# A change to a kernel

A Trainium2 kernel in raw Bass. Each change is traced through the code before it is run; then its result is given, and at the end why.

## The inputs

From the reference program:

~~~python
D_MODEL = 1024
BATCH = 1
SEQ = 256
DEPTH = 2
HEAD_DIM = 64
MOBA_HEADS = 8
SB_HEADS = 8
MOBA_WIDTH = MOBA_HEADS * HEAD_DIM
SB_WIDTH = SB_HEADS * HEAD_DIM
ATTN_IN = 3 * (MOBA_WIDTH + SB_WIDTH)
ATTN_OUT = MOBA_WIDTH + SB_WIDTH
MOBA_BLOCK = 256
MOBA_TOPK = 3
MOBA_Q_CHUNK = 32
SB_Q_BLOCK = 128
ROPE_THETA = 500000.0
ROPE_DIMS = HEAD_DIM // 4
GDN_HEADS = 8
GDN_HEAD_DIM = 128
GDN_WIDTH = GDN_HEADS * GDN_HEAD_DIM
GDN_IN = 4 * GDN_WIDTH + 2 * GDN_HEADS
GDN_CONV = 4
GDN_CHUNK = 64
FFN_HIDDEN = -(-8 * D_MODEL // (3 * 256)) * 256
N_EVEN = (DEPTH + 1) // 2
N_ODD = DEPTH // 2
EPS = 1e-6
CTX_LEN = 256
GRID_W = 64
D_FF = 2816
N_MOD = 9
D_MIX = 1024
F_GROUPS = 4
F_GROUP_DIM = 64
F_W = F_GROUPS * F_GROUP_DIM
CONV_HEADS = 4
CONV_HEAD_DIM = 64
CONV_W = CONV_HEADS * CONV_HEAD_DIM
CONV_K = 3
MLA_HEADS = 8
QK_NOPE = 64
QK_ROPE = 32
V_DIM = 64
Q_LORA = 384
KV_LORA = 256
MLA_OUT = MLA_HEADS * V_DIM
ROPE_BASE = 10000.0
AXIS_ROPE = QK_ROPE // 2
Q_BLOCK = 128
def setup_inputs(seed=0):
    out = dict(first_inputs(seed))
    for name, value in second_inputs(seed + 1).items():
        if name != "x":
            out[name + "_2"] = value
    return out
def setup_inputs(seed=0):
    import zlib
    import numpy as np
    out = dict(_drawn_inputs(seed))
    spreads = {}
    factors = {'norm_mix_g': 2.749,
     'gdn_norm_g': 4.95,
     'ctx_2': 3.817,
     'ffn1_norm_2': 8.0,
     'mix_norm_2': 5.676,
     'q_norm_2': 38.927,
     'kv_norm_2': 41.057,
     'ffn2_norm_2': 42.153,
     'final_norm_2': 8.129}
    for name, (base, spread) in spreads.items():
        noise = np.random.default_rng([zlib.crc32(name.encode()), seed]).standard_normal(out[name].shape)
        drawn = base * np.exp(spread * noise) if base else spread * noise
        out[name] = jnp.asarray(drawn.astype(out[name].dtype))
    for name, factor in factors.items():
        out[name] = (out[name] * factor).astype(out[name].dtype)
    return out
~~~

## The kernel

This version passes the check below. Parts that the changes do not touch are left out, as marked.

~~~python
from contextlib import ExitStack
import numpy as np
import concourse.bass as bass
from concourse import mybir
F32 = mybir.dt.float32
F32R = mybir.dt.float32r
I32 = mybir.dt.int32
ACT = mybir.ActivationFunctionType
ALU = mybir.AluOpType
AX_X = mybir.AxisListType.X
P = 128
D = 1024
KD = D // P
T = 256
NT = T // P
FFN = 2816
EPS = 1e-6
NEG = -1e30
HEADS = 8
DH = 64
SCALE = DH ** -0.5
GD = 128
MLA_QK = 96
MLA_SCALE = float(MLA_QK) ** -0.5
F_DIM = 64
ROPE_THETA = 500000.0
MOD1, MOD2 = 6, 9
RING = 4
AHEAD = 3
BODY = 4
X_BANKS = (1, 2, 3, 6)
FIRST_UNITS = 4
FIRST = 8
HALF = 512
ADA_A, ADA_B, NORM_BANK = 4, 5, 7
FFN_PARTS = ((0, 8), (8, 8), (16, 6))
# ... lines 37 to 96 left out
VECTOR_TILES = (
# ... lines 98 to 102 left out
def vector_columns():
    at = {}
    for n, rows in enumerate(VECTOR_TILES):
        col = n * P
        for name, count in rows:
            at[name] = col
            col += count
    return at
class Linear:
    def __init__(self, kind, weight, kt, n, tokens, row0=0, offsets=None, stride=BODY * P, loads=None, ada=None, **more):
        self.kind, self.weight, self.kt, self.n, self.tokens = kind, weight, kt, n, tokens
        self.row0, self.offsets, self.stride, self.loads, self.ada = row0, offsets, stride, loads, ada
        self.bodies = n // BODY
        self.more = more
        if loads is None and offsets is None:
            self.offsets = [k * P for k in range(BODY)]
    def pieces(self, j, b=None):
        if self.loads is not None:
            return self.loads[j]
        if b is None:
            b, j = j // BODY, j % BODY
        return [(0, b * self.stride + self.offsets[j], P)]
    def columns(self, j):
        return P if self.loads is None else max(a + n for a, _, n in self.loads[j])
def plan():
    st = [("setup",), ("modulation", "first", 0, FIRST_UNITS)]
    def ffn(w_in, w_out, layer, tokens, norm, hosts):
        for n, (f0, nf) in enumerate(FFN_PARTS):
            cols = [f0 * P, FFN + f0 * P, (f0 + 1) * P, FFN + (f0 + 1) * P]
            st.append(Linear("swiglu", (w_in, layer), KD, 2 * nf, tokens, offsets=cols, stride=2 * P, ada=hosts[2 * n]))
            st.append(Linear("residual", (w_out, layer), nf, KD, tokens, row0=f0 * P, source="a", gate=norm,
                             last=n == len(FFN_PARTS) - 1, first=n == 0, ada=hosts[2 * n + 1]))
# ... lines 135 to 172 left out
NORMS = {"mix": ("first", "norm_mix_g", 0, 1.0), "ffn": ("first", "norm_ffn_g", 3, 1.0),
# ... lines 174 to 236 left out
def build(nc, dram, out, stages):
# ... lines 238 to 240 left out
    with ExitStack() as stack:
        def sb(name, shape, dt=F32):
            return stack.enter_context(nc.sbuf_tensor(name, shape, dt))
        def sem(name):
            return stack.enter_context(nc.semaphore(name))
        SLOT = KD * P
# ... lines 247 to 267 left out
        def at(name, kib, shape, dt=F32):
            offset = (base + 63) // 64 * 64 + int(kib * 1024)
            size = int(np.prod(shape[1:])) * 4
            assert offset + size <= limit, (name, offset + size - limit)
            return nc.alloc_sbuf_tensor_at(name, shape, dt, offset=offset)
# ... lines 273 to 326 left out
        ps = stack.enter_context(nc.psum_tensor("ps", [P, 8, 2 * T], F32))
        def const(name, k=None):
            a, n = const_at[name]
            return consts[:, a:a + n] if k is None else consts[:, a + k * T:a + (k + 1) * T]
# ... lines 331 to 368 left out
        def event(name):
            if name not in done:
                done[name] = sem(name)
            return done[name]
        count = {}
        def fires(eng, name, ins, n=1):
            ins.then_inc(event(name), n)
            count[name] = count.get(name, 0) + n
            return count[name]
        def w_rows(lin):
            name, layer = lin.weight
            r = dram[name][layer][lin.row0:lin.row0 + lin.kt * P, :]
            return r.rearrange("(k p) n -> p k n", p=P)
        def streams(tokens):
            return range(tokens // T)
        def cols(c):
            return slice(c * T, (c + 1) * T)
        def over_bodies(eng, lin, turns, emit, first=0):
            if turns - first >= 2:
                with eng.Fori(first, turns) as b:
                    emit(b)
            else:
                for b in range(first, turns):
                    emit(b)
        steps = {"act": [act_chain, 0], "dve": [dve_chain, 0], "pool": [pool_chain, 0]}
        def link(eng, ins, who):
            steps[who][1] += 1
            ins.then_inc(steps[who][0], 1)
            eng.wait_ge(*steps[who])
        def spread(a, n):
            return a.unsqueeze(1).to_broadcast([P, n, a.shape[-1]])
        def tiles_before(st):
            i = next(n for n, s in enumerate(stages) if s is st)
            return sum(s.n for s in stages[:i] if isinstance(s, Linear))
        def units_before(st):
            n = 0
            for s in stages:
                if s is st:
                    return n
                if isinstance(s, Linear):
                    n += s.ada[2] if s.ada else 0
                elif s[0] == "modulation":
                    n += s[3]
        def carries(lin):
            i = next(n for n, s in enumerate(stages) if s is lin)
            return bool(lin.ada) and lin.ada[2] == lin.bodies and i + 1 < len(stages) and isinstance(stages[i + 1], Linear)
        def carried(lin):
            i = next(n for n, s in enumerate(stages) if s is lin)
            return stages[i - 1] if isinstance(stages[i - 1], Linear) and carries(stages[i - 1]) else None
        def blk(j, n=1):
            return proj[:, j * T:(j + n) * T]
        def rows_of(u):
            r = (u % 2) * DH
            q = u // 2 if u < 8 else 12 + (u - 8) // 2
            return slice(r, r + DH), q, q + 4
        def attention_tensor(pe, st):
            mm, tr = nc.tensor.matmul, nc.tensor.transpose
            pe.wait_ge(s_evac, tiles_before(st))
            pe.wait_ge(s_mod, units_before(st))
            pe.wait_ge(s_rope, 2)
            for j in range(4):
                mm(ps[:, j, :], const("swap"), blk(2 * j, 2), start=True, stop=True).then_inc(event("rotated"), 1)
            for m in range(4):
                for i in range(2):
                    v = (8 if m < 2 else 20) + 2 * (m % 2) + i
                    for t in range(NT):
                        last = tr(ps[:, 4 + m, (2 * i + t) * P:(2 * i + t + 1) * P], proj[:, v * T + t * P:v * T + (t + 1) * P], ident)
                last.then_inc(event("values_turned"), 1)
            def scores(u):
                r, q, k = rows_of(u)
                q, k = blk(q), blk(k)
                bank = ps[:, u % 2, :]
                if u < 2:
                    pe.wait_ge(event("roped"), 8)
                else:
                    pe.wait_ge(event("scores_scaled"), u - 1)
                if u < 8:
                    mm(bank[:, 0:P], q[r, 0:P], k[r, 0:P], start=True, stop=True)
                    last = mm(bank[:, P:3 * P], q[r, P:T], k[r, :], start=True, stop=True)
                else:
                    mm(bank[:, 0:T], k[r, 0:P], q[r, :], start=True, stop=True)
                    last = mm(bank[:, T:3 * P], k[r, P:T], q[r, P:T], start=True, stop=True)
                last.then_inc(event("scores"), 1)
            def middle(u):
                bank = ps[:, 2 + u % 2, :]
                p = pr[:, u % 2]
                pe.wait_ge(event("probs"), u + 1)
                if u >= 2:
                    pe.wait_ge(event("weights_out"), u - 1)
                if u < 8:
                    for n in range(3):
                        last = tr(bank[:, n * P:(n + 1) * P], p[:, n * P:(n + 1) * P], ident)
                else:
                    mm(bank[:, 0:T], const("from"), p[:, 0:T], start=True, stop=False)
                    mm(bank[:, P:T], ones, p[:, T:3 * P], start=False, stop=True)
                    last = mm(bank[:, T:3 * P], const("from"), p[:, T:3 * P], start=True, stop=True)
                last.then_inc(event("middle"), 1)
            def values(u):
                pe.wait_ge(event("weights_out"), u + 1)
                if u == 0:
                    pe.wait_ge(event("v_tok_written"), 4)
                if u % 2 == 0 and u >= 4:
                    pe.wait_ge(s_h, st[1] + u // 2 - 1)
                r = slice((u % 2) * DH, (u % 2 + 1) * DH)
                bank = ps[r, 4 + (u // 2) % 2, :]
                w = pt[:, u % 2]
                mm(bank[:, 0:T], v_tok[:, 0, u * DH:(u + 1) * DH], w[:, 0:T], start=True, stop=False)
                last = mm(bank[:, P:T], v_tok[:, 1, u * DH:(u + 1) * DH], w[:, T:3 * P], start=False, stop=True)
                if u % 2:
                    last.then_inc(event("pair_attended"), 1)
            scores(0)
            for i in range(18):
                if i + 1 < 16:
                    scores(i + 1)
                if 1 <= i < 17:
                    middle(i - 1)
                if i >= 2:
                    values(i - 2)
        def attention_scalar(act, st):
            for m in range(4):
                act.wait_ge(event("values_turned"), m + 1)
                dst = v_tok[:, :, 2 * m * P:(2 * m + 2) * P].rearrange("p t (i n) -> p i t n", i=2)
                nc.scalar.copy(dst, ps[:, 4 + m, :].rearrange("p (i t n) -> p i t n", i=2, t=NT)).then_inc(event("v_tok_written"), 1)
            def exps(u):
                act.wait_ge(event("scores_scaled"), u + 1)
                s, p = sc[:, u % 2], pr[:, u % 2]
                if u < 8:
                    nc.scalar.activation(p[:, 0:P], s[:, 0:P], ACT.Exp, bias=stat[:, u, 2:3], accum_out=stat[:, u, 4:5])
                    nc.scalar.activation(p[:, P:3 * P], s[:, P:3 * P], ACT.Exp, bias=stat[:, u, 3:4],
                                         accum_out=stat[:, u, 5:6]).then_inc(event("exps"), 1)
                else:
                    link(act, nc.scalar.activation(p, s, ACT.Abs), "act")
                    link(act, nc.scalar.activation(p, p, ACT.Exp, scale=-1.0), "act")
                    nc.scalar.activation(p, p, ACT.Ln, bias=1.0).then_inc(event("exps"), 1)
            def out_weights(u):
                if u < 8:
                    act.wait_ge(event("middle"), u + 1)
                    nc.scalar.copy(pt[:, u % 2], ps[:, 2 + u % 2, 0:3 * P]).then_inc(event("weights_out"), 1)
                else:
                    act.wait_ge(event("log_weights"), u - 7)
                    nc.scalar.activation(pt[:, u % 2], scn[:, u % 2], ACT.Exp).then_inc(event("weights_out"), 1)
            for i in range(18):
                if i < 16:
                    exps(i)
                if 1 <= i < 17:
                    out_weights(i - 1)
                if i >= 3 and i % 2:
                    b = (i - 3) // 2
                    act.wait_ge(event("pair_attended"), b + 1)
                    nc.scalar.copy(h_hi[:, b, 0:T], ps[:, 4 + b % 2, 0:T]).then_inc(event("att_hi"), 1)
        def attention_vector(dve, st):
            V = nc.vector
            for j in range(8):
                dve.wait_ge(event("rotated"), j // 2 + 1)
                link(dve, V.tensor_tensor(rot[:, j % 2], ps[:, j // 2, (j % 2) * T:(j % 2 + 1) * T], rope[:, 1, :], ALU.mult), "dve")
                dve.wait_ge(event("rope_cos_part"), j + 1)
                V.tensor_tensor(blk(j), blk(j), rot[:, j % 2], ALU.add).then_inc(event("roped"), 1)
            def front(u):
                dve.wait_ge(event("scores"), u + 1)
                if u >= 2:
                    dve.wait_ge(event("probs"), u - 1)
                s, bank = sc[:, u % 2], ps[:, u % 2, 0:3 * P]
                if u < 8:
                    link(dve, V.scalar_tensor_tensor(out=s, in0=bank, scalar=SCALE, in1=const("causal"), op0=ALU.mult, op1=ALU.add), "dve")
                    V.tensor_reduce(stat[:, u, 0:1], s[:, 0:P], AX_X, ALU.max)
                    link(dve, V.tensor_reduce(stat[:, u, 1:2], s[:, P:3 * P], AX_X, ALU.max), "dve")
                    V.tensor_scalar(stat[:, u, 2:4], stat[:, u, 0:2], -1.0, None, ALU.mult).then_inc(event("scores_scaled"), 1)
                else:
                    V.tensor_scalar(s, bank, SCALE, None, ALU.mult).then_inc(event("scores_scaled"), 1)
            def probabilities(u):
                dve.wait_ge(event("exps"), u + 1)
                s, p = sc[:, u % 2], pr[:, u % 2]
                if u < 8:
                    link(dve, V.reciprocal(stat[:, u, 6:8], stat[:, u, 4:6]), "dve")
                    V.tensor_scalar(p[:, 0:P], p[:, 0:P], stat[:, u, 6:7], None, ALU.mult)
                    V.tensor_scalar(p[:, P:3 * P], p[:, P:3 * P], stat[:, u, 7:8], None, ALU.mult).then_inc(event("probs"), 1)
                else:
                    link(dve, V.scalar_tensor_tensor(out=p, in0=s, scalar=0.0, in1=p, op0=ALU.max, op1=ALU.add), "dve")
                    V.tensor_tensor(p, p, const("valid"), ALU.mult).then_inc(event("probs"), 1)
            def log_weights(u):
                dve.wait_ge(event("middle"), u + 1)
                dve.wait_ge(event("sb_masked"), u - 7)
                V.tensor_tensor(scn[:, u % 2], scn[:, u % 2], ps[:, 2 + u % 2, 0:3 * P], ALU.subtract).then_inc(event("log_weights"), 1)
            for i in range(18):
                if i < 16:
                    front(i)
                if 1 <= i < 17:
                    probabilities(i - 1)
                    if i - 1 >= 8:
                        log_weights(i - 1)
                if i >= 3 and i % 2:
                    b = (i - 3) // 2
                    dve.wait_ge(event("att_hi"), b + 1)
                    V.tensor_tensor(h_lo[:, b, 0:T], ps[:, 4 + b % 2, 0:T], h_hi[:, b, 0:T].bitcast(F32), ALU.subtract).then_inc(s_h, 1)
        def attention_gpsimd(pool, st):
            pool.wait_ge(s_rope, 2)
            for j in range(8):
                pool.wait_ge(event("rotated"), j // 2 + 1)
                nc.gpsimd.tensor_tensor(blk(j), blk(j), rope[:, 0, :], ALU.mult).then_inc(event("rope_cos_part"), 1)
            for u in range(8, 16):
                pool.wait_ge(event("scores_scaled"), u + 1)
                if u >= 10:
                    pool.wait_ge(event("weights_out"), u - 1)
                nc.gpsimd.tensor_tensor(scn[:, u % 2], sc[:, u % 2], const("invalid"), ALU.add).then_inc(event("sb_masked"), 1)
        GROUPS = 4
        def head_t(kind, h, c=None):
            b = blk(8 * kind + h)
            return b if c is None else b[:, c * P:(c + 1) * P]
        def delta_tensor(pe, st):
            mm, tr = nc.tensor.matmul, nc.tensor.transpose
            pe.wait_ge(s_silu, delta_silus(st))
            pe.wait_ge(s_mod, units_before(st))
            for t in range(NT):
                last = tr(ps[:, 0, t * P:(t + 1) * P], proj[:, 32 * T + t * P:32 * T + (t + 1) * P], ident)
            last.then_inc(event("ab_turned"), 1)
            for j in range(8):
                pe.wait_ge(event("qk_squared"), j + 1)
                if j >= 2:
                    pe.wait_ge(event("qk_logs"), j - 1)
                mm(ps[:, 2 + j % 2, :], ones, sq[:, j % 2], start=True, stop=True).then_inc(event("qk_sums"), 1)
            pe.wait_ge(event("g_ready"), 1)
            mm(ps[:, 1, 0:16], const("upto"), gates[:, 6].rearrange("p c h -> p (c h)"), start=True, stop=True)
            mm(ps[:, 1, 16:32], ones, gates[:, 6].rearrange("p c h -> p (c h)"), start=True, stop=True).then_inc(event("g_summed"), 1)
            pe.wait_ge(event("gate_exps"), 1)
            pe.wait_ge(event("qk_normed"), 8)
            def prepare(gr):
                pe.wait_ge(event("gate_rows_in"), gr + 1)
                if gr:
                    pe.wait_ge(event("group_prepared"), gr)
                mm(ps[:, 0, :], ones, d_a[:].rearrange("p m n -> p (m n)"), start=True, stop=True)
                mm(ps[:, 1, :], ones, d_b[:].rearrange("p m n -> p (m n)"), start=True, stop=True)
                for m in range(4):
                    h, c = 2 * gr + m // 2, m % 2
                    mm(ps[:, 2, m * P:(m + 1) * P], head_t(1, h, c), head_t(1, h, c), start=True, stop=True)
                    last = mm(ps[:, 3, m * P:(m + 1) * P], head_t(1, h, c), head_t(0, h, c), start=True, stop=True)
                last.then_inc(event("group_products"), 1)
            def merge(G, level, s):
                n = (G * 7 + level) * 2 + s
                pe.wait_ge(event("merge_masked"), n + 1)
                if level == 0:
                    pe.wait_ge(event("group_prepared"), 2 * G + 2)
                else:
                    pe.wait_ge(event("merged"), n - 1)
                for m in range(4):
                    last = mm(ps[:, s, m * P:(m + 1) * P], inv_m[:, s, m], inv_x[:, s, m], start=True, stop=True)
                last.then_inc(event("merge_bx"), 1)
            def merge2(G, level, s):
                n = (G * 7 + level) * 2 + s
                pe.wait_ge(event("merge_bx_copied"), n + 1)
                for m in range(4):
                    if level < 6:
                        mm(ps[:, 2 + s, m * P:(m + 1) * P], inv_y[:, s, m], inv_t[:, s, m], start=True, stop=True)
                for m in range(4):
                    last = mm(ps[:, 4 + s, m * P:(m + 1) * P], inv_t[:, s, m], inv_y[:, s, m], start=True, stop=True)
                last.then_inc(event("merge_xbx"), 1)
            def turn(gr, s):
                pe.wait_ge(event("merged"), 14 * (gr // 2) + 14)
                if s == 0 and gr:
                    pe.wait_ge(s_h, st[1] + 2 * gr)
                for m in range(4):
                    tr(ps[:, 4 * s, m * P:(m + 1) * P], head_t(2, 2 * gr + m // 2, m % 2), ident)
                for i in range(2):
                    last = tr(ps[:, 4 * s + 1, i * P:(i + 1) * P], head_t(1, 2 * gr + i, 0), ident)
                last.then_inc(event("kv_turned"), 1)
            def first_values(gr, s):
                pe.wait_ge(event("first_rhs"), gr + 1)
                for i in range(2):
                    last = mm(ps[:, 4 * s + 1, i * P:(i + 1) * P], inv_y[:, s, 2 * i], r_in[:, s, i], start=True, stop=True)
                last.then_inc(event("first_values"), 1)
            def new_state(gr, s):
                pe.wait_ge(event("first_values_copied"), gr + 1)
                for i in range(2):
                    last = mm(ps[:, 4 * s + 2, i * P:(i + 1) * P], kn[:, s, i], v_new[:, s, 2 * i], start=True, stop=True)
                last.then_inc(event("state_made"), 1)
            def keys_by_state(gr, s):
                pe.wait_ge(event("state_copied"), gr + 1)
                for i in range(2):
                    last = mm(ps[:, 4 * s + 2, i * P:(i + 1) * P], head_t(1, 2 * gr + i, 1), state[:, s, i], start=True, stop=True)
                last.then_inc(event("k_state"), 1)
            def second_values(gr, s):
                pe.wait_ge(event("second_rhs"), gr + 1)
                for i in range(2):
                    last = mm(ps[:, 4 * s + 3, i * P:(i + 1) * P], inv_y[:, s, 2 * i + 1], r_in[:, s, i], start=True, stop=True)
                last.then_inc(event("second_values"), 1)
            def outputs(gr, s):
                pe.wait_ge(event("second_values_copied"), gr + 1)
                for i in range(2):
                    o = ps[:, 4 * s, i * T:(i + 1) * T]
                    mm(o[:, 0:P], v_new[:, s, 2 * i], att_t[:, s, 2 * i], start=True, stop=True)
                    mm(o[:, P:T], v_new[:, s, 2 * i + 1], att_t[:, s, 2 * i + 1], start=True, stop=False)
                    last = mm(o[:, P:T], state[:, s, i], q_g[:, s, i], start=False, stop=True)
                last.then_inc(event("delta_out"), 1)
            def output_sums(gr, s):
                pe.wait_ge(event("delta_squared"), gr + 1)
                mm(ps[:, 4 * s + 1, :], ones, o_sq[:, s], start=True, stop=True).then_inc(event("delta_sums"), 1)
            for G in range(2):
                prepare(2 * G)
                prepare(2 * G + 1)
                for level in range(7):
                    for s in range(2):
                        merge(G, level, s)
                    for s in range(2):
                        merge2(G, level, s)
                for step in (turn, first_values, new_state, keys_by_state, second_values, outputs, output_sums):
                    for s in range(2):
                        step(2 * G + s, s)
        def delta_silus(st):
            i = next(n for n, s in enumerate(stages) if s is st)
            return stages[i - 1].silu0 + stages[i - 1].n
        def delta_scalar(act, st):
            A = nc.scalar.activation
            act.wait_ge(s_silu, delta_silus(st))
            act.wait_ge(event("ab_copied"), 1)
            A(gates[:, 3], gates[:, 1], ACT.Sigmoid).then_inc(event("beta_ready"), 1)
            link(act, A(gates[:, 2], gates[:, 0], ACT.Abs), "act")
            link(act, A(gates[:, 2], gates[:, 2], ACT.Exp, scale=-1.0), "act")
            A(gates[:, 4, 0], heads_c[:, 0], ACT.Exp)
            A(gates[:, 2], gates[:, 2], ACT.Ln, bias=1.0).then_inc(event("gate_logs"), 1)
            for j in range(8):
                if j >= 2:
                    act.wait_ge(event("qk_sums"), j - 1)
                A(sq[:, j % 2], blk(2 * j, 2), ACT.Square).then_inc(event("qk_squared"), 1)
                if j >= 1:
                    qk_log(act, j - 1)
            qk_log(act, 7)
# ... lines 694 to 724 left out
        def rstd_of(s):
            return o_r[:, 2 * s:2 * s + 2].rearrange("p a n -> p (a n)")
        def qk_log(act, j):
            act.wait_ge(event("qk_sums"), j + 1)
            nc.scalar.activation(qk_r[:, j], ps[:, 2 + j % 2, :], ACT.Ln, bias=const("eps")).then_inc(event("qk_logs"), 1)
        def delta_vector(dve, st):
            V = nc.vector
# ... lines 732 to 778 left out
            def merged(G, level, s):
                n = (G * 7 + level) * 2 + s
                dve.wait_ge(event("merge_xbx"), n + 1)
                if level < 6:
                    V.tensor_tensor(inv_x[:, s], inv_x[:, s], ps[:, 2 + s, :].rearrange("p (m n) -> p m n", m=4), ALU.subtract)
                V.tensor_tensor(inv_y[:, s], inv_y[:, s], ps[:, 4 + s, :].rearrange("p (m n) -> p m n", m=4), ALU.subtract).then_inc(event("merged"), 1)
            def first_rhs(gr, s):
                dve.wait_ge(event("kv_turned"), gr + 1)
                link(dve, V.tensor_copy(vn[:, s], ps[:, 4 * s, :].rearrange("p (m n) -> p m n", m=4)), "dve")
                for i in range(2):
                    h = 2 * gr + i
                    V.tensor_scalar(kn[:, s, i], ps[:, 4 * s + 1, i * P:(i + 1) * P], gates[:, 2, 0, h:h + 1], None, ALU.mult)
                    last = V.tensor_scalar(r_in[:, s, i], vn[:, s, 2 * i], gates[:, 3, 0, h:h + 1], None, ALU.mult)
                last.then_inc(event("first_rhs"), 1)
            two = lambda n: ps[:, n, 0:T].rearrange("p (m n) -> p m n", m=2)
            def new_values(s):
                return v_new[:, s].rearrange("p (i c) n -> p i c n", i=2)
            def first_copied(gr, s):
                dve.wait_ge(event("first_values"), gr + 1)
                V.tensor_copy(new_values(s)[:, :, 0], two(4 * s + 1)).then_inc(event("first_values_copied"), 1)
            def state_copied(gr, s):
                dve.wait_ge(event("state_made"), gr + 1)
                V.tensor_copy(state[:, s], two(4 * s + 2)).then_inc(event("state_copied"), 1)
# ... lines 802 to 812 left out
            def second_copied(gr, s):
                dve.wait_ge(event("second_values"), gr + 1)
                V.tensor_copy(new_values(s)[:, :, 1], two(4 * s + 3)).then_inc(event("second_values_copied"), 1)
            def gated(gr, s):
                dve.wait_ge(event("delta_rstd"), gr + 1)
                g = vec[:, vec_at["gdn_norm_g"]:vec_at["gdn_norm_g"] + 1]
                link(dve, V.scalar_tensor_tensor(out=o_sq[:, s], in0=ps[:, 4 * s, :], scalar=g, in1=rstd_of(s), op0=ALU.mult, op1=ALU.mult), "dve")
                V.tensor_tensor(o_sq[:, s], o_sq[:, s], blk(24 + 2 * gr, 2), ALU.mult).then_inc(event("delta_gated"), 1)
            def gated_lo(gr, s):
                dve.wait_ge(event("delta_hi"), gr + 1)
                V.tensor_tensor(h_lo[:, 2 * gr:2 * gr + 2, 0:T], o_sq[:, s].rearrange("p (b n) -> p b n", b=2),
                                h_hi[:, 2 * gr:2 * gr + 2, 0:T].bitcast(F32), ALU.subtract).then_inc(s_h, 2)
# ... lines 825 to 833 left out
        def delta_gpsimd(pool, st):
            for G in range(2):
                for level in range(7):
                    for s in range(2):
                        n = (G * 7 + level) * 2 + s
                        pool.wait_ge(event("group_prepared"), 2 * G + 2)
                        if level:
                            pool.wait_ge(event("merge_bx"), n - 1)
                        nc.gpsimd.tensor_tensor(inv_m[:, s], inv_l[:, s], spread(const(f"merge{level}"), 4), ALU.mult).then_inc(event("merge_masked"), 1)
        def mixer_base(st):
            return 0 if st[1] == 0 else 1
# ... lines 845 to 881 left out
            def fourier_out(i):
                f, c = i % 2, i // 2
                act.wait_ge(event("fourier_done"), b + i + 1)
                nc.scalar.copy(h_hi[:, f, cols(c)], ps[:, 2 + i % 2, 0:T]).then_inc(event("mixed_hi"), 1)
# ... lines 886 to 905 left out
        def latent_parts(n_s):
            return ([(11 + k, 3 + k, c) for k in range(2) for c in range(2)],
                    [(8 + k, k, c) for k in range(3) for c in range(n_s)])
        def lat_base(st):
            return 0 if mixer_base(st) == 0 else 10
        def mixer_vector(dve, st):
            V = nc.vector
# ... lines 913 to 916 left out
            def squares(i, first, n, tok):
                V.tensor_tensor(sq[:, i, 0:tok], proj2[:, first, 0:tok], proj2[:, first, 0:tok], ALU.mult)
                for k in range(1, n):
                    link(dve, V.tensor_tensor(tmp2[:, 0:tok], proj2[:, first + k, 0:tok], proj2[:, first + k, 0:tok], ALU.mult), "dve")
                    last = V.tensor_tensor(sq[:, i, 0:tok], sq[:, i, 0:tok], tmp2[:, 0:tok], ALU.add)
                    if k < n - 1:
                        link(dve, last, "dve")
                last.then_inc(event("latents_squared"), 1)
# ... lines 925 to 927 left out
            def fourier_lo(i):
                f, c = i % 2, i // 2
                dve.wait_ge(event("mixed_hi"), b + i + 1)
                V.tensor_tensor(h_lo[:, f, cols(c)], ps[:, 2 + i % 2, 0:T], h_hi[:, f, cols(c)].bitcast(F32), ALU.subtract).then_inc(event("mixed_lo"), 1)
# ... lines 932 to 938 left out
                def lo(k):
                    _, dst, c = parts[k]
                    dve.wait_ge(event("latent_hi"), n0 + k + 1)
                    V.tensor_tensor(lat_lo[:, dst, cols(c)], tmp[:, (n0 + k) % 4], lat_hi[:, dst, cols(c)].bitcast(F32), ALU.subtract).then_inc(event("lat_written"), 1)
# ... lines 943 to 946 left out
                    if k:
                        lo(k - 1)
                lo(len(parts) - 1)
            dve.wait_ge(event("k_rotated"), mixer_base(st) + 1)
            link(dve, V.tensor_tensor(tmp2[:, 0:T], ps[:, 6, 0:T], const("sin2"), ALU.mult), "dve")
            link(dve, V.tensor_tensor(proj2[:, 13, 0:T], proj2[:, 13, 0:T], const("cos2"), ALU.mult), "dve")
            link(dve, V.tensor_tensor(proj2[:, 13, 0:T], proj2[:, 13, 0:T], tmp2[:, 0:T], ALU.add), "dve")
            for f in range(2):
                tap = lambda n: vec[:, vec_at["conv_w_2"] + 6 * layer + 2 * n + f:vec_at["conv_w_2"] + 6 * layer + 2 * n + f + 1]
                u, y = proj2[:, 4 + f, 0:tokens], cv[:, f, 0:tokens]
                link(dve, V.tensor_tensor(u, u, proj2[:, 6 + f, 0:tokens], ALU.mult), "dve")
                link(dve, V.tensor_scalar(y, u, tap(1), None, ALU.mult), "dve")
                for n, to, of in ((0, 1, 0), (2, 0, 1)):
                    for c in streams(tokens):
                        a = y[:, c * T + to:c * T + to + T - 1]
                        last = V.scalar_tensor_tensor(out=a, in0=u[:, c * T + of:c * T + of + T - 1], scalar=tap(n), in1=a, op0=ALU.mult, op1=ALU.add)
                    link(dve, last, "dve")
                V.tensor_tensor(y, y, proj2[:, 2 + f, 0:tokens], ALU.mult).then_inc(event("conv_mixed"), 1)
            for f in range(2):
                dve.wait_ge(event("conv_mixed"), nb + f + 1)
                dve.wait_ge(event("conv_hi"), nb + f + 1)
                last = V.tensor_tensor(h_lo[:, 2 + f, 0:tokens], cv[:, f, 0:tokens], h_hi[:, 2 + f, 0:tokens].bitcast(F32), ALU.subtract)
            last.then_inc(s_h, 4 * n_s)
        def mla_units(st):
            units = [(h, 0, 0, 2 * T) for h in range(HEADS)]
            return units + ([(h, T, T, T) for h in range(HEADS)] if st[1] == 0 else [])
        def mla_base(st):
            return 0 if st[1] == 0 else 16
        def mla_tensor(pe, st):
            mm, tr = nc.tensor.matmul, nc.tensor.transpose
            units, b0, L = mla_units(st), mla_base(st), mixer_base(st)
            pe.wait_ge(s_evac, tiles_before(st))
            for h in range(HEADS):
                if h >= 4:
                    pe.wait_ge(event("q_roped"), 8 * L + h - 3)
                mm(ps[:, h % 4, 0:T], const("swap2")[0:MLA_QK], qh[0:MLA_QK, h, 0:T], start=True, stop=True).then_inc(event("q_rotated"), 1)
            for h in range(HEADS):
                if h >= 2:
                    pe.wait_ge(event("v_tok2_written"), 8 * L + h - 1)
                for t in range(4):
                    last = tr(ps[:, 4 + h % 2, t * P:(t + 1) * P], kv[:, h, t * P:(t + 1) * P], ident)
                last.then_inc(event("v2_turned"), 1)
            pe.wait_ge(event("v_tok2_written"), 8 * L + 8)
            pe.wait_ge(event("keys_whole"), 8 * L + 8)
            pe.wait_ge(event("q_roped"), 8 * L + 8)
            def scores(i):
                h, q0, k0, nk = units[i]
                if i >= 2:
                    pe.wait_ge(event("mla_exps"), b0 + i - 1)
                for t in range(NT):
                    last = mm(ps[:, 2 * (i % 2) + t, 0:nk], qh[0:MLA_QK, h, q0 + t * P:q0 + (t + 1) * P], kv[0:MLA_QK, h, k0:k0 + nk],
                              start=True, stop=True)
                last.then_inc(event("mla_scores"), 1)
            def middle(i):
                _, _, _, nk = units[i]
                pe.wait_ge(event("mla_probs"), b0 + i + 1)
                if i >= 1:
                    pe.wait_ge(event("mla_copied_act"), b0 + i)
                    pe.wait_ge(event("mla_copied_dve"), b0 + i)
                for t in range(NT):
                    for k in range(nk // P):
                        last = tr(ps[:, 4 + t, k * P:(k + 1) * P], p2[:, i % 2, t, k * P:(k + 1) * P], ident)
                last.then_inc(event("mla_turned"), 1)
            def values(i):
                h, q0, k0, nk = units[i]
                pe.wait_ge(event("mla_copied_act"), b0 + i + 1)
                pe.wait_ge(event("mla_copied_dve"), b0 + i + 1)
                if i % 2 == 0 and i >= 4:
                    pe.wait_ge(s_h, st[2] + i // 2 - 1)
                r = slice((i % 2) * DH, (i % 2 + 1) * DH)
                for k in range(nk // P):
                    last = mm(ps[r, 6 + (i // 2) % 2, 0:T], v_tok2[:, k0 // P + k, h * DH:(h + 1) * DH], pt2[:, i % 2, k], start=(k == 0), stop=(k == nk // P - 1))
                if i % 2:
                    last.then_inc(event("mla_pair"), 1)
            n = len(units)
            scores(0)
            for i in range(n + 2):
                if i + 1 < n:
                    scores(i + 1)
                if 1 <= i < n + 1:
                    middle(i - 1)
                if i >= 2:
                    values(i - 2)
        def mla_scalar(act, st):
            units, b0, L = mla_units(st), mla_base(st), mixer_base(st)
            for h in range(HEADS):
                act.wait_ge(event("v2_turned"), 8 * L + h + 1)
                v = ps[:, 4 + h % 2, :].rearrange("p (t n) -> p t n", t=4)[:, :, DH:P]
                nc.scalar.copy(v_tok2[:, :, h * DH:(h + 1) * DH], v).then_inc(event("v_tok2_written"), 1)
                nc.scalar.copy(kv[DH:MLA_QK, h, :], proj2[DH:MLA_QK, 13, :]).then_inc(event("keys_whole"), 1)
            n = len(units)
            def exps(i):
                _, _, _, nk = units[i]
                act.wait_ge(event("mla_max"), b0 + i + 1)
                for t in range(NT):
                    last = nc.scalar.activation(p2[:, i % 2, t, 0:nk], ps[:, 2 * (i % 2) + t, 0:nk], ACT.Exp, scale=MLA_SCALE,
                                                bias=stat2[:, i, 2 + t:3 + t], accum_out=stat2[:, i, 4 + t:5 + t])
                last.then_inc(event("mla_exps"), 1)
            for i in range(n + 2):
                if i < n:
                    exps(i)
                if 1 <= i < n + 1:
                    nk = units[i - 1][3]
                    act.wait_ge(event("mla_turned"), b0 + i)
                    nc.scalar.copy(pt2[:, (i - 1) % 2, 0:nk // P, 0:P], ps[:, 4, 0:nk].rearrange("p (k n) -> p k n", n=P)).then_inc(event("mla_copied_act"), 1)
                if i >= 3 and i % 2:
                    b = (i - 3) // 2
                    act.wait_ge(event("mla_pair"), b0 // 2 + b + 1)
                    nc.scalar.copy(h_hi[:, 4 + b % 4, cols(b // 4)], ps[:, 6 + b % 2, 0:T]).then_inc(event("mla_hi"), 1)
        def mla_vector(dve, st):
            V = nc.vector
            units, b0, L = mla_units(st), mla_base(st), mixer_base(st)
            for h in range(HEADS):
                dve.wait_ge(event("q_rotated"), 8 * L + h + 1)
                r = slice(DH, MLA_QK)
                q = qh[r, h, 0:T]
                V.tensor_tensor(rot2[r, h % 2], ps[r, h % 4, 0:T], const("sin2")[r], ALU.mult)
                link(dve, V.tensor_tensor(q, q, const("cos2")[r], ALU.mult), "dve")
                V.tensor_tensor(q, q, rot2[r, h % 2], ALU.add).then_inc(event("q_roped"), 1)
            n = len(units)
            def maxima(i):
                _, _, _, nk = units[i]
                dve.wait_ge(event("mla_scores"), b0 + i + 1)
                for t in range(NT):
                    last = V.tensor_reduce(stat2[:, i, t:t + 1], ps[:, 2 * (i % 2) + t, 0:nk], AX_X, ALU.max)
                link(dve, last, "dve")
                V.tensor_scalar(stat2[:, i, 2:4], stat2[:, i, 0:2], -MLA_SCALE, None, ALU.mult).then_inc(event("mla_max"), 1)
            def probabilities(i):
                _, _, _, nk = units[i]
                dve.wait_ge(event("mla_exps"), b0 + i + 1)
                link(dve, V.reciprocal(stat2[:, i, 6:8], stat2[:, i, 4:6]), "dve")
                for t in range(NT):
                    p = p2[:, i % 2, t, 0:nk]
                    last = V.tensor_scalar(p, p, stat2[:, i, 6 + t:7 + t], None, ALU.mult)
                last.then_inc(event("mla_probs"), 1)
            for i in range(n + 2):
                if i < n:
                    maxima(i)
                if 1 <= i < n + 1:
                    nk = units[i - 1][3]
                    probabilities(i - 1)
                    dve.wait_ge(event("mla_turned"), b0 + i)
                    V.tensor_copy(pt2[:, (i - 1) % 2, 0:nk // P, P:T], ps[:, 5, 0:nk].rearrange("p (k n) -> p k n", n=P)).then_inc(event("mla_copied_dve"), 1)
                if i >= 3 and i % 2:
                    b = (i - 3) // 2
                    dve.wait_ge(event("mla_hi"), b0 // 2 + b + 1)
                    d = (slice(None), 4 + b % 4, cols(b // 4))
                    V.tensor_tensor(h_lo[d], ps[:, 6 + b % 2, 0:T], h_hi[d].bitcast(F32), ALU.subtract).then_inc(s_h, 1)
        def lat_blocks(lin):
            i = next(n for n, s in enumerate(stages) if s is lin)
            total = 0
            for s in stages[:i]:
                if not isinstance(s, Linear) and s[0] == "mixer":
                    total += 4 + 3 * (1 if s[1] else 2)
            return total
        block = stack.enter_context(nc.Block())
        @block.sync
        def _(sp):
            head = const_at["upto"][0]
            sp.dma_start(consts[:, 0:head], dram["constants"][:, 0:head]).then_inc(s_in, 16)
            sp.wait_ge(s_zero, 1)
            n = 0
            for t, rows in enumerate(VECTOR_TILES):
                r = 0
                for name, k in rows:
                    src = {"b_mod_2": lambda: dram["b_mod_2"][0:1], "b_mod_2'": lambda: dram["b_mod_2"][1:2]}.get(name, lambda: dram[name])()
                    rank = len(src.shape)
                    letters = "abc"[:rank]
                    flat = src.rearrange(" ".join(letters) + " -> (" + " ".join(letters) + ")") if rank > 1 else src
                    sp.dma_start(vec_in[r:r + k, t, :], flat.rearrange("(r q) -> r q", q=P)).then_inc(s_in, 16)
                    r += k
                    n += 1
            sp.dma_start(x_in[:], dram["x"][0].rearrange("(t p) d -> p t d", p=P)).then_inc(s_xin, 16)
            sp.dma_start(ctx_in[:], dram["ctx_2"][0].rearrange("(t p) d -> p t d", p=P)).then_inc(s_xin, 16)
            def load_tables():
                sp.dma_start(consts[:, head:], dram["constants"][:, head:]).then_inc(s_rest, 16)
                sp.dma_start(pos_i[:], dram["positions"].to_broadcast([P, T])).then_inc(s_rest, 16)
                sp.dma_start(heads_c[:, 0, :], dram["gdn_a_log"].to_broadcast([P, HEADS])).then_inc(s_rest, 16)
                sp.dma_start(heads_c[:, 1, :], dram["gdn_dt_bias"].to_broadcast([P, HEADS])).then_inc(s_rest, 16)
            def load(lin, j, b):
                g = lin.g0 + (j if b is None else BODY * b + j)
                first = lin.g0 + j
                slot = first % RING
                if not (isinstance(g, int) and g < RING):
                    sp.wait_ge(s_lo, g - RING + 1)
                rows = w_rows(lin)
                dst = raw[:, slot, 0:lin.kt * P].rearrange("p (k n) -> p k n", k=lin.kt)
                for to, col, n in lin.pieces(j, b):
                    src = rows[:, :, bass.ds(col, n)]
                    sp.dma_start(dst[:, :, to:to + n], src).then_inc(s_raw[slot], 16)
            def unit_pair(ada, k, u):
                which, first, unit0 = ada
                name, per = ("ada_w", 2 * MOD1) if which == "first" else ("w_mod_2", 2 * MOD2)
                layer, column = first // per, first % per - unit0
                w = dram[name][layer].rearrange("(k p) n -> p k n", p=P)
                src = w[:, 2 * k:2 * k + 2, bass.ds((u + column) * HALF, HALF)]
                if isinstance(u, int) and u < FIRST_UNITS:
                    i = KD // 2 * u + k
                    if i >= FIRST:
                        sp.wait_ge(s_ada_use, 2 * (i - FIRST + 1))
                    sp.dma_start(ada_first[:, i % FIRST], src).then_inc(s_first[i % FIRST], 16)
                    return
                sp.wait_ge(s_ada_use, KD * u + 2 * (k - 1))
                sp.dma_start(ada_raw[:, k % 2], src).then_inc(s_ada_in[k % 2], 16)
            pending = None
            for st in stages:
                if not isinstance(st, Linear) and st[0] == "modulation":
                    for u in range(st[3]):
                        for k in range(KD // 2):
                            unit_pair((st[1], st[2], 0), k, u)
                        if u == 2:
                            load_tables()
                        if u < len(tiles) and u < BODY:
                            load(*tiles[u], None)
                if not isinstance(st, Linear):
                    continue
                hosted = st.ada[2] if st.ada else 0
                ada = (st.ada[0], st.ada[1], st.unit0) if st.ada else None
                for j in range(BODY if st.loads is None else st.n):
                    if st.g0 + j >= stages[1][3]:
                        load(st, j, None)
                    if pending and j < BODY:
                        unit_pair(pending[0], j, pending[1])
                pending = None
                if st.loads is None:
                    with_unit = min(hosted + 1, st.bodies)
                    over_bodies(sp, st, with_unit, lambda b: [(load(st, k, b), unit_pair(ada, k, b + (st.unit0 - 1))) for k in range(BODY)], 1)
                    over_bodies(sp, st, st.bodies, lambda b: [load(st, k, b) for k in range(BODY)], max(with_unit, 1))
                if hosted and hosted == st.bodies:
                    pending = (ada, st.unit0 + hosted - 1)
            for k in range(BODY if pending else 0):
                unit_pair(pending[0], k, pending[1])
            if any(not isinstance(s, Linear) and s[0] == "norm" and s[1] == "final" for s in stages):
                sp.wait_ge(s_outc, 2)
            sp.dma_start(out[0].rearrange("(t p) d -> p t d", p=P), y_out[:]).then_inc(s_out, 16)
            sp.wait_ge(s_out, 16)
        @block.gpsimd
        def _(pool):
            for st in stages:
                if isinstance(st, Linear):
                    pass
                elif st[0] == "setup":
                    for k in range(KD):
                        pool.wait_ge(s_sq, k + 1)
                        if k:
                            pool.wait_ge(event("input_squares_added"), k)
                            last = nc.gpsimd.tensor_tensor(ssq[:], ssq[:], sq[:, k % 2, :], ALU.add)
                        else:
                            last = nc.gpsimd.tensor_copy(ssq[:], sq[:, 0, :])
                        last.then_inc(event("input_squares_added"), 1) if k < KD - 1 else last.then_inc(s_ssq, 1)
                elif st[0] == "attention":
                    attention_gpsimd(pool, st)
                elif st[0] == "delta":
                    delta_gpsimd(pool, st)
        @block.tensor
        def _(pe):
            mm, tr = nc.tensor.matmul, nc.tensor.transpose
            def tile(lin, j, b, h_waits):
                g = lin.g0 + (j if b is None else BODY * b + j)
                slot = (lin.g0 + j) % RING
                m = P if b is not None else lin.columns(j)
                n = lin.tokens
                src = lin.more.get("source", "h")
                s0 = lin.more.get("source0", 0)
                hi, lo = {"h": (h_hi, h_lo), "a": (a_hi, a_lo), "lat": (lat_hi, lat_lo)}[src]
                pe.wait_ge(s_lo, g + 1)
                if not (isinstance(g, int) and g < RING):
                    pe.wait_ge(s_evac, g - RING + 1)
                for k in range(lin.kt):
                    if h_waits is not None:
                        pe.wait_ge(*h_waits(k))
                    for w, v in ((w_hi, hi), (w_lo, hi), (w_hi, lo)):
                        last = mm(ps[0:m, slot, 0:n], w[:, slot, k * P:k * P + m], v[:, s0 + k, 0:n],
                                  start=(k == 0 and w is w_hi and v is hi), stop=(k == lin.kt - 1 and v is lo))
                last.then_inc(s_tile, 1)
            def unit_sums(lin_ada, unit0, b):
                dual = lin_ada[0] == "second"
                pe.wait_ge(s_ada_use, KD * (unit0 + b + 1))
                if not (isinstance(b, int) and unit0 + b == 0):
                    pe.wait_ge(s_mod, unit0 + b)
                for c in range(2 if dual else 1):
                    for q in range(4):
                        last = tr(ps[:, ADA_A + c, q * P:(q + 1) * P], ada_acc[:, c, q * P:(q + 1) * P], ident)
                last.then_inc(s_ada_T, 1)
# ... lines 1231 to 1309 left out
        def tile_of(g):
            return tiles[g] if g < len(tiles) else None
# ... lines 1312 to 1325 left out
            def body(b):
                for k in range(BODY):
                    split(lin, k + ahead, b)
                    if k:
                        after_body(lin, k, b)
                    epilogue(lin, k, b)
                    if not k:
                        after_body(lin, k, b)
# ... lines 1334 to 1339 left out
        def split_index(lin, j, b):
            g = lin.g0 + (j if b is None else BODY * b + j)
            return g, (lin.g0 + j) % RING
        def raw_count(lin, j, b):
            if b is None:
                return 16 * lin.dmas[j]
            return 16 * (lin.dmas[j % BODY] + j // BODY) + 16 * b
        @block.scalar
        def _(act):
            A = nc.scalar.activation
            def split(lin, j, b):
                g, slot = split_index(lin, j, b)
                n = lin.kt * P
                act.wait_ge(s_raw[slot], raw_count(lin, j, b))
                if not (isinstance(g, int) and g < RING):
                    act.wait_ge(s_tile, g - RING + 1)
                nc.scalar.copy(w_hi[:, slot, 0:n], raw[:, slot, 0:n]).then_inc(s_hi, 1)
# ... lines 1357 to 1428 left out
        def _(dve):
            V = nc.vector
            def split(lin, j, b):
                g, slot = split_index(lin, j, b)
                n = lin.kt * P
                dve.wait_ge(s_hi, g + 1)
                V.tensor_tensor(w_lo[:, slot, 0:n], raw[:, slot, 0:n], w_hi[:, slot, 0:n].bitcast(F32), ALU.subtract).then_inc(s_lo, 1)
            def mod_columns(which, c, u, n, b=None):
                t = mod1[:] if which == "first" else mod2[:, c]
                return t[:, 4 * u:4 * u + n] if b is None else t[:, bass.ds(b * 4 + 4 * u, n)]
# ... lines 1439 to 1462 left out
            def ada_sum(which, first, u_run, b):
                dual = which == "second"
                dve.wait_ge(s_ada_T, u_run + b + 1)
                for c in range(2 if dual else 1):
                    dst = mod_columns(which, c, first, 4, b)
                    last = V.tensor_reduce(dst, ps[:, ADA_A + c, :].rearrange("p (q n) -> p q n", q=4), AX_X, ALU.add)
                last.then_inc(s_mod, 1)
# ... lines 1470 to 1481 left out
            def last_of_body(lin, b):
                if lin.ada and b == lin.bodies - 1 and b < lin.ada[2] and not carries(lin):
                    ada_sum(lin.ada[0], lin.ada[1], lin.unit0, b)
# ... lines 1485 to 1560 left out
            def squares(lin, k):
                n = lin.tokens
                dve.wait_ge(s_sq, lin.sq0 + k + 1)
                add_squares(k, n)
# ... lines 1565 to 1585 left out
            def modulation(stack_, layer, i, c):
                if stack_ == "first":
                    return mod1[:, (MOD1 * layer + i) * KD:(MOD1 * layer + i + 1) * KD], \
                        vec[:, vec_at["ada_b"] + (MOD1 * layer + i) * KD:][:, 0:KD]
                a = vec_at["b_mod_2'" if layer else "b_mod_2"] + i * KD
                return mod2[:, c, (MOD2 * layer + i) * KD:(MOD2 * layer + i + 1) * KD], vec[:, a:a + KD]
# ... lines 1592 to 1597 left out
                            def epi(lin, j, b):
                                epilogue(lin, j, b)
                                if j:
                                    squares(lin, j - 1)
# ... lines 1602 to 1637 left out
                        def lo(m):
                            k, c = parts[m]
                            dve.wait_ge(s_nhi, i0 + m + 1)
                            V.scalar_tensor_tensor(out=h_lo[:, k, cols(c)], in0=tmp[:, (i0 + m) % 4], scalar=coef[:, c, 1, k:k + 1],
                                                   in1=h_hi[:, k, cols(c)].bitcast(F32), op0=ALU.add, op1=ALU.subtract).then_inc(s_h, 1)
# ... lines 1643 to 1688 left out
_INS = ["x", "c", "positions", "ada_w", "ada_b", "norm_mix_g", "norm_ffn_g", "attn_w_in", "attn_w_out", "gdn_w_in",
# ... lines 1690 to 1693 left out
def kernel(**inputs):
# ... lines 1695 to 1699 left out
    dram = {name: nc.dram_tensor(f"in_{name}", list(a.shape), mybir.dt.from_np(a.dtype), kind="ExternalInput").ap()
            for name, a in arrays.items()}
    out = nc.dram_tensor("out", [1, T, D], F32, kind="ExternalOutput").ap()
# ... lines 1703 to 1706 left out
~~~

## The check

Each version is built for the chip and then run in the instruction-level simulator with its race detector on. The run must end, and the outputs must be finite and agree with the reference within bounds. A version can fail by a data race, a semaphore race, a deadlock, NaN or inf, wrong values, a read of memory that it has not written, or a refusal by the build. The simulator fills memory that was never written with NaN and refuses most reads of bytes that still belong to an earlier tile.

## Change 1, to the kernel above

~~~diff
--- before.py
+++ after.py
@@ -549,13 +549,14 @@
                 dve.wait_ge(event("middle"), u + 1)
                 dve.wait_ge(event("sb_masked"), u - 7)
                 V.tensor_tensor(scn[:, u % 2], scn[:, u % 2], ps[:, 2 + u % 2, 0:3 * P], ALU.subtract).then_inc(event("log_weights"), 1)
+            front(0)
             for i in range(18):
-                if i < 16:
-                    front(i)
                 if 1 <= i < 17:
                     probabilities(i - 1)
-                    if i - 1 >= 8:
-                        log_weights(i - 1)
+                if i + 1 < 16:
+                    front(i + 1)
+                if 8 <= i - 1 < 16:
+                    log_weights(i - 1)
                 if i >= 3 and i % 2:
                     b = (i - 3) // 2
                     dve.wait_ge(event("att_hi"), b + 1)
@@ -1079,12 +1080,14 @@
                     p = p2[:, i % 2, t, 0:nk]
                     last = V.tensor_scalar(p, p, stat2[:, i, 6 + t:7 + t], None, ALU.mult)
                 last.then_inc(event("mla_probs"), 1)
+            maxima(0)
             for i in range(n + 2):
-                if i < n:
-                    maxima(i)
+                if 1 <= i < n + 1:
+                    probabilities(i - 1)
+                if i + 1 < n:
+                    maxima(i + 1)
                 if 1 <= i < n + 1:
                     nk = units[i - 1][3]
-                    probabilities(i - 1)
                     dve.wait_ge(event("mla_turned"), b0 + i)
                     V.tensor_copy(pt2[:, (i - 1) % 2, 0:nk // P, P:T], ps[:, 5, 0:nk].rearrange("p (k n) -> p k n", n=P)).then_inc(event("mla_copied_dve"), 1)
                 if i >= 3 and i % 2:
~~~

### Trace

1. The diff, in order.
   - Attention hunk on VectorE: `front(0)` moves ahead of the loop. Trip i now runs `probabilities(i-1)`, `front(i+1)`, `log_weights(i-1)`, then the h_lo subtraction. It touches `sc`, `pr`, `scn`, `stat`, PSUM banks 0 to 5, and the semaphores scores, scores_scaled, exps, probs, sb_masked, middle and log_weights.
   - MLA hunk on VectorE: `maxima(0)` is hoisted. Trip i now runs `probabilities(i-1)`, `maxima(i+1)`, the bank-5 copy, then the h_lo subtraction. It touches `stat2`, `p2`, `pt2`, banks 0 to 3 and 5 to 7, and the mla_* semaphores.
   - No new operand, shape or buffer appears, so legality and space do not change.

2. Trips of the attention loop. The new queue is: front(0); i=0 front(1); i=1 prob(0), front(2); i=9 prob(8), front(10), log_weights(8), h_lo b=3; i=14 prob(13), front(15), log_weights(13); i=15 prob(14), log_weights(14), h_lo b=6; i=16 prob(15), log_weights(15); i=17 h_lo b=7. Each unit 0 to 15 gets one front and one probabilities, and units 8 to 15 get one log_weights, so every semaphore total is unchanged.

3. Can the early `front(i+1)` block for ever? It waits `dve.wait_ge(event("scores"), u + 1)` and, for u >= 2, `dve.wait_ge(event("probs"), u - 1)`.
   - At i=9, probs >= 9 comes from prob(8), just ahead on the same queue.
   - Scores 11 comes from PE trip 9, `scores(10)`, which waits scores_scaled >= 9, meaning front(8), already issued at trip 7.
   - Ahead of it on PE stand middle(7), needing probs 8 and weights_out 6, and values(6), needing weights_out 7 and s_h +2. Units 0 to 6 take weights_out from middle copies, and the s_h rise comes from h_lo b=1 at trip 5.
   - At i=14, scores(15) has values(11) ahead of it, needing weights_out 12. That is out_weights(11), needing log_weights(11), issued at VectorE trip 12.
   - The h_lo wait at trip 9, att_hi 4, needs values(7), which needs weights_out 8; nothing there waits on a later VectorE instruction.
   No cycle is present in attention.

4. Same-engine effects around the moved front. `probabilities(u)` for u >= 8 reads `in0=s` in an operation followed by `link`, so that read of `sc[:, u % 2]` has completed before front(u+2) writes the slot. For u < 8 it does not touch `sc`. ScalarE's read of the slot in exps(u) is covered by `dve.wait_ge(event("exps"), u + 1)`. PE cannot overwrite the score bank early, because scores(u+2) waits scores_scaled >= u+1. These pairs close.

5. The other reader of `sc` is GpSimd: `nc.gpsimd.tensor_tensor(scn[:, u % 2], sc[:, u % 2], const("invalid"), ALU.add).then_inc(event("sb_masked"), 1)`. Does anything hold front(u+2) until that read of slot u % 2 is done?
   - Old order: log_weights(u), with `dve.wait_ge(event("sb_masked"), u - 7)`, stood in trip u+1, ahead of front(u+2) in trip u+2. For u=8, sb_masked >= 1 preceded front(10).
   - New order: in trip 9, front(10) comes first and log_weights(8) after it. Front(10) writes `sc[:, 0]` by `V.tensor_scalar(s, bank, SCALE, None, ALU.mult)`, and the sb_masked wait follows.

6. Search for a transitive order, u=8. Front(10) knows scores 11, probs 9, exps 9 and what these imply.
   - exps(8) on ScalarE needs scores_scaled 9 and follows out_weights(6); out_weights(6) waits on middle, not on GpSimd.
   - scores(10) on PE follows middle(7) and values(6). Their weights_out values are at most 7, all from units below 8, which have no GpSimd part.
   - prob(8) waits exps only.
   The sole wait on sb_masked in the printed attention code is the one in log_weights. GpSimd itself waits only scores_scaled >= 9 for this unit. So the GpSimd read of `sc[:, 0]` and the VectorE write of `sc[:, 0]` are both released after front(8), with no edge between them.

7. Is this only the first trip? For u=10, front(12) runs in trip 11 before log_weights(10). Its PE and ScalarE history reaches out_weights(8), hence log_weights(8) and sb_masked 1; sb_masked 3 is not implied. For u=13, front(15) in trip 14 precedes the wait for sb_masked 6, and the history reaches only units up to 11. The gap repeats for units 8 to 13, six pairs in all. Units 14 and 15 have no later front.

8. Could the engines' port sharing order the pair? The Trainium skill's page on SBUF describes the VectorE and GpSimd pair as an exclusive lock for certain instructions, with the winner decided by which issues first. That gives no fixed order between this read and this write. The skill's architecture overview states that engines run in parallel and synchronise only through semaphores. The order is therefore absent, whatever the timing.

9. Other attention buffers. `scn[:, u % 2]` is rewritten by GpSimd only after weights_out >= u-1, which for u=10 is 9, out_weights(8), so log_weights(8) has finished. `pr[:, u % 2]` is rewritten by exps(u) after out_weights(u-2), which implies middle(u-2). Bank 2 + u % 2 is rewritten by middle(u) after weights_out >= u-1. `stat` has its own row per unit. These close.

10. The MLA hunk, trips by hand. i=0: maxima(1). i=1: prob(0), maxima(2), copy(0). i=8: prob(7), maxima(9), copy(7). With n=16 the last maxima is 15, at i=14.
    - maxima(9) needs scores(9) in PE trip 8, which waits mla_exps >= b0+8, meaning exps(7). Ahead on PE are middle(6), needing both copies at b0+6, and values(5), needing copies at b0+6. VectorE issued copy(5) at trip 6. No cycle.
    - maxima(9) reads banks 2 and 3. exps(8) reads banks 0 and 1, and exps(9) waits mla_max >= b0+10. PE refills banks 2 and 3 only at scores(11), after exps(9). No bank meets two engines.
    - The copy still waits mla_turned, and `stat2` is indexed per unit.
    This hunk closes without fault.

11. Weighing. The counts agree, neither loop deadlocks, and the MLA reorder is covered by its waits. The attention reorder puts the overwrite of `sc[:, u % 2]` ahead of the only wait proving that GpSimd has read the slot. The missing order holds on every schedule and first appears at front(10) against GpSimd unit 8. Wrong values would depend on GpSimd actually running late, whereas the race detector needs only the missing order. The forecast is a data race on `sc`.

Verdict before the run: it fails with a data race (chance of passing: 4 in 100).

### Result

The version failed with a data race.

~~~text
RaceCondition: Single-core race (core 0)
WRITE(sc_63) without proper synchronization with prior op READ(sc_63) which is Pool instruction #22, but this WRITE is only synchronized with Pool instructions through #21.
Prior Instruction I-2244 :  PL TensorTensor wait:S[scores_scaled]>=9 out=[dt.float32@scn_64_set:[[768, 128], [1, 384]]] in=[dt.float32@sc_63_set:[[768, 128], [1, 384]], dt.float32@consts_set+2178:[[4611, 128], [1, 384]]] op=AluOpType.add  update:S[sb_masked]++1
Current Instruction I-19449 : DVE TensorScalarPtr wait:S[probs]>=9 out=[dt.float32@sc_63_set:[[768, 128], [1, 384]]] in=[dt.float32@ps_set:[[4096, 128], [1, 384]], 0.125] op0=AluOpType.mult reverse0=False op1=AluOpType.bypass reverse1=False apply_transpose=False is_tensor_scalar_addr=False is_scalar_tensor_tensor=False is_tensor_tensor_scan=False negate_second_output=False  update:S[scores_scaled]++1
~~~

## Trying a fix

Step 5 found this fault: Pool instruction #22 is the unit 8 read of `sc_63` that raises `sb_masked`, and I-19449, with `S[probs]>=9`, is `front(10)`. A repair can make `front(u)` wait for `sb_masked` at u - 9, for u from 10 to 15.

~~~diff
--- before.py
+++ after.py
@@ -526,4 +526,6 @@
             def front(u):
                 dve.wait_ge(event("scores"), u + 1)
+                if u >= 10:
+                    dve.wait_ge(event("sb_masked"), u - 9)
                 if u >= 2:
                     dve.wait_ge(event("probs"), u - 1)
~~~

Unit u - 2 raises `sb_masked` to u - 9, so the wait covers the GpSimd read before the slot is rewritten, in all six pairs. The new risk is a deadlock. For u >= 12 that GpSimd unit needs `out_weights(u - 4)`, hence `log_weights(u - 4)`, which VectorE issues in trip u - 3, ahead of `front(u)` in trip u - 1. No total changes. The MLA hunk appears covered, so a hidden second fault is the smaller remaining risk. Chance of passing: 93 in 100.

The patched version passed the check.

The passing run confirms that the one wait removes the race and brings no deadlock; the patched version was not run on a chip. The patch cures the fault and keeps both reorders. It gives up only the overlap of `front(u)` with a GpSimd read of unit u - 2 that is still running. The MLA hunk passed together with the attention hunk, not alone.

## Why change 1 failed

The message and the Trainium skill's architecture overview give the rule: engines run in parallel and synchronize only through semaphores, so a writer has to wait, directly or through a chain of waits, until the reader of the slot is done. Before the change `log_weights(8)` ran in trip 9 and `front(10)` in trip 10, so the `sb_masked` wait came first. A chip lacks the order too, so a late GpSimd read could take unit 10's scores; that harm was not run.

The trace in hindsight. The forecast before the run of change 1 was right, and by the real cause. Steps 5 and 6 decided it, and step 7's six pairs, units 8 to 13, recount correctly. The "units up to 11" of step 7 holds for the PE history: VectorE's own `log_weights(12)`, in trip 13, had also waited for `sb_masked` 5, which is still short of the 6 that `front(15)` needs.

The patched version keeps both reorders and adds only the wait. Its pass shows, for the simulator, that the MLA reorder of step 10 and the other attention buffers of step 9 raise no fault there, and that the loops of step 3 end. No second fault showed. No deciding step leaned on a left-out line.

To carry over. When a software-pipelined loop moves a producer ahead of a consumer step on the same engine, list every wait in the step it overtakes and check whether one of them was the only proof that another engine had finished reading the slot the producer rewrites.
